# A change to a kernel

A Trainium2 kernel in raw Bass for eight cores. Each change is traced through the code before it is run; then its result is given, and at the end why.

## The inputs

From the reference program:

~~~python
D_MODEL = 1024
BATCH = 8
SEQ = 4096
DEPTH = 2
DEC_BATCH = 8
DEC_SEQ = 16
PAST_LEN = 1024
CHUNK = 64
N_EVEN = (DEPTH + 1) // 2
N_ODD = DEPTH // 2
MIX_W = D_MODEL // 2
PROJ_W = 5 * MIX_W
CONV_A_W = 31
CONV_B_W = 3
HEAD_DIM_C = 64
N_HEADS_C = MIX_W // HEAD_DIM_C
BAND_CHUNKS = 8
ATT_WINDOW = BAND_CHUNKS * CHUNK
BAND = ATT_WINDOW + CHUNK
REL_CLIP = 4 * CHUNK
SGU_CHUNK = 128
SGU_GROUPS = 4
SGU_GDIM = MIX_W // SGU_GROUPS
FFN_HIDDEN = ((8 * D_MODEL // 3 + 255) // 256) * 256
NEG_INF = -1e30
kernel_name = 'hybrid_streaming_conv_band_attn_sgu_step'
def setup_inputs(seed: int = 0) -> dict:
    key = jax.random.key(seed)
    ks = jax.random.split(key, 32)
    att_cache = min(ATT_WINDOW, PAST_LEN)
    def nrm(k, shape, scale):
        return jax.random.normal(k, shape, jnp.float32) * scale
    return {
        'x_prompt': nrm(ks[0], (BATCH, SEQ, D_MODEL), 1.0),
        'x_sample': nrm(ks[1], (DEC_BATCH, DEC_SEQ, D_MODEL), 1.0),
        'cache_conv_a': nrm(ks[2], (N_EVEN, DEC_BATCH, CONV_A_W - 1, MIX_W), 0.5),
        'cache_conv_b': nrm(ks[3], (N_EVEN, DEC_BATCH, CONV_B_W - 1, MIX_W), 0.5),
        'cache_k': nrm(ks[4], (N_ODD, DEC_BATCH, att_cache, N_HEADS_C, HEAD_DIM_C), 1.0),
        'cache_v': nrm(ks[5], (N_ODD, DEC_BATCH, att_cache, N_HEADS_C, HEAD_DIM_C), 1.0),
        'norm_mix_even': 1.0 + nrm(ks[6], (N_EVEN, D_MODEL), 0.1),
        'w_in_even': nrm(ks[7], (N_EVEN, D_MODEL, PROJ_W), D_MODEL ** -0.5),
        'conv_a_w': nrm(ks[8], (N_EVEN, CONV_A_W, MIX_W), CONV_A_W ** -0.5),
        'conv_a_b': nrm(ks[9], (N_EVEN, MIX_W), 0.01),
        'ln_a_g': 1.0 + nrm(ks[10], (N_EVEN, MIX_W), 0.1),
        'ln_a_b': nrm(ks[11], (N_EVEN, MIX_W), 0.01),
        'conv_b_w': nrm(ks[12], (N_EVEN, CONV_B_W, MIX_W), CONV_B_W ** -0.5),
        'w_out_even': nrm(ks[13], (N_EVEN, 2 * MIX_W, D_MODEL), (2 * MIX_W) ** -0.5),
        'norm_mix_odd': 1.0 + nrm(ks[14], (N_ODD, D_MODEL), 0.1),
        'w_in_odd': nrm(ks[15], (N_ODD, D_MODEL, PROJ_W), D_MODEL ** -0.5),
        'q_norm_g': 1.0 + nrm(ks[16], (N_ODD, HEAD_DIM_C), 0.1),
        'k_norm_g': 1.0 + nrm(ks[17], (N_ODD, HEAD_DIM_C), 0.1),
        'rel_bias': nrm(ks[18], (N_ODD, N_HEADS_C, 2 * REL_CLIP + 1), 0.1),
        'sgu_ln_g': 1.0 + nrm(ks[19], (N_ODD, MIX_W), 0.1),
        'sgu_ln_b': nrm(ks[20], (N_ODD, MIX_W), 0.01),
        'sgu_w': nrm(ks[21], (N_ODD, SGU_GROUPS, SGU_CHUNK, SGU_CHUNK), SGU_CHUNK ** -0.5),
        'sgu_b': 1.0 + nrm(ks[22], (N_ODD, SGU_GROUPS, SGU_CHUNK), 0.1),
        'w_out_odd': nrm(ks[23], (N_ODD, 2 * MIX_W, D_MODEL), (2 * MIX_W) ** -0.5),
        'norm_ffn': 1.0 + nrm(ks[24], (DEPTH, D_MODEL), 0.1),
        'w_gate_up': nrm(ks[25], (DEPTH, D_MODEL, 2 * FFN_HIDDEN), D_MODEL ** -0.5),
        'w_down': nrm(ks[26], (DEPTH, FFN_HIDDEN, D_MODEL), FFN_HIDDEN ** -0.5),
    }
~~~

## The kernel

This version passes the check below. Parts that the changes do not touch are left out, as marked.

~~~python
import os
from contextlib import ExitStack
import numpy as np
import concourse.bass as bass
import concourse.mybir as mybir
from concourse.bass_utils import run_bass_kernel_spmd
F32 = mybir.dt.float32
BF16 = mybir.dt.bfloat16
AF = mybir.ActivationFunctionType
ALU = mybir.AluOpType
AXX = mybir.AxisListType.X
D = 1024
TT = 512
SEQ = 4096
NS = 16
NPT = SEQ // TT
NPASS = NPT // 2
# ... lines 18 to 20 left out
G0, V0, G1, V1, C0, H0, B0, C1, H1, B1 = range(10)
OUT0, F0 = 10, 14
Q0, Q1, K0, K1, VV, SV, U0, U1 = 52, 53, 54, 55, 56, 58, 60, 61
OUT1, F1 = 62, 66
HALF = 6
NPAIR = 11
# ... lines 27 to 46 left out
UNITS = ffn_units()
# ... lines 48 to 65 left out
def unit_slots(l, u):
    base = (F0, F1)[l]
    return (base + FF[u],) if u[0] != "D" else (base + FF[u + (0,)], base + FF[u + (1,)])
def unit_blocks(l, u):
    sl = unit_slots(l, u)
    if u[0] != "D":
# ... lines 72 to 84 stand in the diff
        self.bank = {}
        self.full = False
# ... lines 87 to 89 left out
def ring_places():
# ... lines 91 to 99 left out
            owner[k] = g
        pos += size
    return place, over
PLACE, OVER = ring_places()
HALVES = [s for s in range(NSLOT) if half_blocks(s)]
def lanes_of(P):
    return (0, 1, 2) if P == 0 else (0, 1)
FFN_PART = {base + n: name[3] if name[0] == "D" else 0 for base in (F0, F1) for n, name in enumerate(FFN)}
def last_user(g):
    P, s = divmod(g, NSLOT)
# ... lines 110 to 119 left out
def build(tally):
# ... lines 121 to 133 left out
    yp = dout("yp", [NPT, 128, 8, TT]); ys = dout("ys", [128, 8, NS])
# ... lines 135 to 140 left out
    ext_b = nc.dram_tensor("ext_b", [8, 128 * 513], F32, kind="Internal")
    with ExitStack() as es:
        def sb_t(name, shape, dt):
            return es.enter_context(nc.sbuf_tensor(name, list(shape), dt))
        def up(name, *key, by=1):
            if name not in sems:
                sems[name] = es.enter_context(nc.semaphore(name))
            tally.n[name] = tally.n.get(name, 0) + by
            k = (name,) + key
            if not tally.full:
                assert k not in tally.val, k
                tally.val[k] = tally.n[name]
            return sems[name], by
        def landed(name, *key):
            if name not in sems:
                sems[name] = es.enter_context(nc.semaphore(name))
            tally.n[name] = tally.n.get(name, 0) + 16
            if not tally.full:
                tally.val[(name,) + key] = tally.n[name]
            return sems[name], 16
        def at(name, *key):
            if name not in sems:
                sems[name] = es.enter_context(nc.semaphore(name))
            if not tally.full:
                return sems[name], 1
            return sems[name], tally.val[(name,) + key]
# ... lines 167 to 169 left out
        U = [sb_t("U%d" % i, [128, 8192], F32) for i in range(2)]
        xT = [sb_t("xT%d" % i, [128, 8, TT], F32) for i in range(2)]
# ... lines 172 to 306 left out
        lanes = [prompt_lane(0), prompt_lane(1), sample_lane()]
        pair_hid = ("11", "21", "12", "22", "T2", "T3", "T4")
        def hidden(j, part):
            if part == "T1":
                if j >= HALF:
                    return bf16v(Ub[1], 14336 + (j - HALF) * 1024, 512)
                part = "12"
            pl = j % HALF
            return bf16v(Ub[pl // 3], pl % 3 * 7168 + pair_hid.index(part) * 1024, 512)
# ... lines 316 to 332 left out
        sg = {"11": lanes[0].stmp[:, 0, :], "21": lanes[0].stmp[:, 1, :], "12": lanes[1].stmp[:, 0, :], "22": lanes[1].stmp[:, 1, :]}
        def next_x(P, i, q):
            if P == 0 or q == 0:
                return lanes[i].xT[:, 2 * q:2 * q + 2, :]
            if q > 1:
                return lanes[i].xnew[:, 2 * q - 4:2 * q - 2, :]
            u = spare(P - 1, 1)[i]
            return Vbf[:, 4 * u:4 * u + 4, :].rearrange("p a b -> p (a b)").rearrange("p (a b) -> p a b", a=2)
# ... lines 341 to 367 left out
        def more(product, u, c, blocks):
            product(u, c, blocks[-1:], first=False)
        def tensor_program(e):
# ... lines 371 to 376 left out
            def take(product, *done, only=None):
                p = turn[0] % 4 if only is None else only
                turn[0] += only is None
                for s in handoff[2 * p]:
                    e.wait_ge(*at(*s))
                for s in handoff[2 * p + 1]:
                    if s not in handoff[2 * p]:
                        e.wait_ge(*at(*s))
                handoff[2 * p] = handoff[2 * p + 1] = list(done)
                tally.bank[product] = 2 * p
                return 2 * p
# ... lines 388 to 393 left out
            def proj(P, s, i, b, src, ks, ready=None, first=True, last=True, k0=0, tell=True):
                NT = lanes[i].NT
                for j, k in enumerate(ks):
                    if ready is not None:
                        e.wait_ge(*at(*ready(k)))
                    for m in range(2):
                        ins = e.matmul(ps[:, b + m, 0:NT], plain(P, s, k - k0, m), src(k),
                                       start=first and j == 0, stop=last and j == len(ks) - 1)
                if tell:
                    ins.then_inc(*up("mm", P, s, i))
            def rows(i):
                return lambda k: lanes[i].hT[:, k, :]
# ... lines 406 to 436 left out
            def layer0(P):
                for s in range(10):
                    weights(P, s)
                    p = (0, 0, 1, 1, 0, 0, 0, 1, 1, 1)[s]
                    for i in lanes_of(P):
                        done = (("sig", P, p, i), ("abuf", P, p, i), None, None, ("ccp", P, p, i), ("z", P, p, i),
# ... lines 443 to 472 left out
            def first_slot(P, r, s, done):
                weights(P, s)
                for i in (0, 1):
                    b = take(("mm", P, s, i), *done(i))
                    src = lambda k: lanes[i].hU[:, k, :]
                    proj(P, s, i, b, src, range(4), lambda k: ("hua", P, r, i, k // 2), last=False, tell=False)
                    if i == 1:
                        stat(P, r, 1)
# ... lines 481 to 497 stand in the diff
                    elif u[0] == "D" and u[2] == 0:
                        e.wait_ge(*at("hp" if c < 4 else "ht", P, l, j, PART_OF[c]))
                def product(u, c, blocks=None, first=True, last=True):
                    todo = unit_blocks(l, u) if blocks is None else blocks
                    sl, n = unit_slots(l, u)[0], UNITS.index(u) % 2
                    b = 2 * (py if c in (1, 6, 5, 3) else px if c == 2 else pz) + n
                    if first and c in (1, 2, 7):
                        grab(b, free_of(P, l, u, {1: 3, 2: 2, 7: 4}[c]))
                    if first and c in (6, 5, 3, 4):
                        e.wait_ge(*at(*seen(P, l, u, {6: 1, 5: 6, 3: 5, 4: 7}[c])))
                    ready(u, c, todo[-1][3])
                    for n, (s, nb, kb, op) in enumerate(todo):
                        o = PLACE[P * NSLOT + s] + (QUARTER[c] * nb + kb) * 128
                        rhs = hidden(op, PART_OF[c]) if u[0] == "D" else rows_of(P, l, c)[:, op, :]
                        ins = e.matmul(ps[:, b, :], ringv[:, o:o + 128], rhs, start=first and n == 0 and c in (1, 2, 7),
                                       stop=last and n == len(todo) - 1, skip_group_check=True)
                    tally.bank[("w", P, sl, c)] = b
                    if last:
                        ins.then_inc(*up("w", P, sl, c))
                def both_tiles(u):
                    sl = unit_slots(l, u)[0]
                    for i in lanes_of(P):
                        b = take(("mm", P, sl, i), ("dn", P, l, u[1], u[2], i) if u[0] == "D" else
                                 ("gate" if u[0] == "G" else "hid", P, l, u[1], i))
                        blocks = unit_blocks(l, u)
# ... lines 523 to 535 left out
                def unit_weights(u):
                    for s in unit_slots(l, u):
                        weights(P, s)
                prev = None
                for u in UNITS:
                    split = u[0] == "D" and u[1] == 1 and u[2] < 2
                    blocks = unit_blocks(l, u)
# ... lines 543 to 546 left out
                    if u == ("D", 1, 0):
                        v = ("D", 1, 1)
                        vb = unit_blocks(l, v)
                        unit_weights(u)
                        product(u, 1, blocks[:-1], last=False)
                        product(u, 2, blocks[:-1], last=False)
                        product(prev, 3)
                        product(u, 7, blocks[:-1], last=False)
                        product(prev, 4)
# ... lines 556 to 574 stand in the diff
                        if prev is not None:
                            product(prev, 4)
                        product(u, 7)
                        product(u, 5)
                    prev = u
# ... lines 580 to 582 left out
                for i in lanes_of(P):
                    done = ("dn", P, l, 1, 3, i) if P == 0 else ("res", P, 2 if l == 0 else 4, i, 3)
                    b = take(("mm", P, sb_, i), done, only=None if P == 0 else px if i == 0 else aux)
                    def src(k):
# ... lines 587 to 606 left out
            def token_major(P, s, i, half):
                done = (("vc", P, i, half) if s == VV else ("svraw",) if i == 2 else ("svn", P, i, half),) + ((("vst", half),) if s == VV and P == NPASS - 1 and i == 1 else ())
# ... lines 609 to 715 left out
            def layer1(P):
                first_slot(P, 2, Q0, lambda i: (("qev", P, Q0, i),))
# ... lines 718 to 723 stand in the diff
                        head_stat(P, s - 1, i)
                weights(P, VV)
                weights(P, VV + 1)
                for i in (0, 1):
                    token_major(P, VV, i, 0)
                    token_major(P, VV, i, 1)
                    head_stat(P, K1, i)
# ... lines 731 to 741 stand in the diff
                    if u[0] == "S" and u[2] in key_blocks(2 * P, u[1]):
                        scores(P, 0, u[1], u[2])
                    elif u[0] == "V":
# ... lines 745 to 747 left out
                    elif u[0] == "F":
# ... lines 749 to 757 left out
                            u_slot(P, f % 2, f // 2 - 2)
                        if P == 0 and f == 3:
# ... lines 760 to 765 stand in the diff
                    elif u[0] == "V":
                        values(P, 1, u[1])
                    elif u[0] == "F":
# ... lines 769 to 795 left out
        def scalar_program(e):
            def act(out, in_, func, scale=1.0, bias=None):
                if bias is None:
                    return e.activation(out=out, in_=in_, func=func, scale=scale)
                return e.activation(out=out, in_=in_, func=func, scale=scale, bias=bias)
# ... lines 801 to 815 left out
            def conv_out(P, i, p):
# ... lines 817 to 821 left out
                ins.then_inc(*up("acv", P, i, p))
                for m in range(2):
# ... lines 824 to 829 stand in the diff
                act(L.tmp, ps[:, b, 0:L.NT], AF.Square).then_inc(*up("lnsq", P, i))
                if i < 2:
                    e.wait_ge(*at("hista", P, 1))
                e.wait_ge(*at("lnvar", P, i))
# ... lines 834 to 839 stand in the diff
                        c = 2 * p + m
                        ins = act(L.aout[:, c, :], L.acv[p][:, m, :], AF.Silu, scale=vcol(VC["lag"] + c), bias=vcol(VC["lab"] + c))
                ins.then_inc(*up("aout", P, i))
            def layer0(P):
                for s in range(10):
                    p = (0, 0, 1, 1, 0, 0, 0, 1, 1, 1)[s]
                    for i in lanes_of(P):
                        L = lanes[i]
                        if s in (G0, G1):
                            e.wait_ge(*at("mm", P, s, i))
                            if s == G1:
                                e.wait_ge(*at("abuf", P, 0, i))
# ... lines 852 to 858 stand in the diff
                            b = bank("mm", P, s, i)
                            act(L.sc, ps[:, b:b + 2, 0:L.NT], AF.Copy).then_inc(*up("ccp", P, p, i))
                        elif s in (V0, V1) and i == 2:
# ... lines 862 to 870 left out
                    elif s == C0:
                        if P == 0:
                            ln_act(P, 2)
                        conv_out(P, 1, 0)
                    elif s == H0:
                        conv_out(P, 0, 1)
# ... lines 877 to 883 stand in the diff
                        squares(P, 1, i, q)
                        if i == 1 and q == 0:
                            rs_of(P, 1, 0)
            def swiglu(P, l):
                F, r = ((F0, 1), (F1, 3))[l]
                for i in lanes_of(P):
# ... lines 890 to 894 left out
                    if i < 2:
                        e.wait_ge(*at("gl", P, r, i))
                        act(L.stmp, L.stmp, AF.Silu).then_inc(*up("gate", P, l, 0, i))
                    else:
                        e.wait_ge(*at("mm", P, F, 2))
# ... lines 900 to 902 left out
                        act(L.stmp, ps[:, b:b + 2, 0:NS], AF.Silu).then_inc(*up("gate", P, l, 0, 2))
                kept = {1: rs[0][:, :], 5: rs[1][:, :]}
                order = [u for u in UNITS if u[0] != "D"]
                def keep(u, c):
# ... lines 907 to 909 left out
                    part = {1: 11, 5: 22, 6: 21}[c]
# ... lines 911 to 941 left out
                prev = None
                for u in UNITS:
                    if P > 0:
                        rest(prev, u)
                    elif u[0] == "G":
                        for i in lanes_of(P):
# ... lines 948 to 951 left out
                            act(L.stmp, ps[:, b:b + 2, 0:L.NT], AF.Silu).then_inc(*up("gate", P, l, u[1], i))
                    prev = u
# ... lines 954 to 962 left out
                elif P + 1 < NPASS:
                    for q in (2, 3, 1, 0):
                        for i in (0, 1):
                            L = lanes[i]
                            e.wait_ge(*at("x%dp%d" % (i, q), P + 1))
                            if q == 2:
# ... lines 969 to 987 stand in the diff
                    e.wait_ge(*at("qev", P, s, i))
                    src = L.qg[0]
                else:
                    e.wait_ge(*at("mm", P, s, i))
                    b = bank("mm", P, s, i)
                    src = ps[:, b:b + 2, 0:L.NT]
                act(L.sqt[s % 2], src, AF.Square).then_inc(*up("sqt", P, s, i))
            def head_rs(P, s, i):
                L = lanes[i]
                e.wait_ge(*at("hn", P, s, i))
                if s >= K0:
                    e.wait_ge(*at("qt", P, s - 2, i))
# ... lines 1000 to 1013 left out
            def gate_rs(P, i, half):
# ... lines 1015 to 1017 left out
                src = mv[0:np_, i, 2 * half:2 * half + n, 1]
# ... lines 1019 to 1107 left out
        def vector_program(e):
            def tt(out, in0, in1, op):
                return e.tensor_tensor(out=out, in0=in0, in1=in1, op=op)
# ... lines 1111 to 1116 left out
            def scale_rows(P, r, i, ks):
# ... lines 1118 to 1120 left out
                for k in ks:
                    x = next_x(P, i, k // 2)[:, k % 2, :] if r == 0 else L.xT[:, k, :]
                    stt(L.hT[:, k, :], L.rs[:, :], vcol(NORM_G[r] + k), x, ALU.mult, ALU.mult).then_inc(*up("h", P, r, i, k))
            def residual(P, r, i, q, product):
                L = lanes[i]
                e.wait_ge(*at("mm", *product))
                b = bank("mm", *product)
                x2 = L.xT[:, 2 * q:2 * q + 2, :]
                tt(x2, ps[:, b:b + 2, 0:L.NT], x2, ALU.add).then_inc(*up("res", P, r, i, q))
            def unscaled(P, r, i):
                L = lanes[i]
# ... lines 1132 to 1139 stand in the diff
                b = bank("mm", P, s, i)
                c2 = slice(2 * p, 2 * p + 2)
                if i == 2:
                    e.wait_ge(*at("sst", 0))
                    tt(L.sab[:, c2, 30:30 + NS], ps[:, b:b + 2, 0:NS], L.sc, ALU.mult).then_inc(*up("abuf", P, p, 2))
                    e.wait_ge(*at("abuf", P, p, 2))
                    for m in range(2):
# ... lines 1147 to 1149 left out
                        tt(L.prod, bcast(L.sab[:, c, 0:NS], [[1, NS], [1, 31]]), bcast(L.cawT[:, c:c + 1], [[0, NS], [4, 31]]),
                           ALU.mult).then_inc(*up("sprod", c))
                        e.wait_ge(*at("sprod", c))
                        e.tensor_reduce(out=L.acv[p][:, m, :], in_=L.prod, axis=AXX, op=ALU.add).then_inc(*up("sred", c))
# ... lines 1154 to 1179 left out
            def gated_rows(P, p, i):
# ... lines 1181 to 1199 left out
            def b_rows(P, p, i):
                L = lanes[i]
                s = B0 if p == 0 else B1
                e.wait_ge(*at("mm", P, s, i))
                e.wait_ge(*at("c3", P, p, i, 2, 1))
                b = bank("mm", P, s, i)
                tt(L.cat2[:, 2 * p:2 * p + 2, :], ps[:, b:b + 2, 0:L.NT], L.sc, ALU.mult).then_inc(*up("cat", P, p, i))
            def conv_cast(P, i, p):
                L = lanes[i]
                e.wait_ge(*at("acv", P, i, p))
                e.tensor_copy(out=L.xbf[p], in_=L.acv[p]).then_inc(*up("xbf", P, i, p))
            def ln_dve(P, i):
                L = lanes[i]
                e.wait_ge(*at("lnsq", P, i))
                b = bank("lnmm", P, i)
                stt(L.tmp, ps[:, b + 1, 0:L.NT], 1.0, L.tmp, ALU.mult, ALU.subtract).then_inc(*up("lnvar", P, i))
                mean = bcast(ps[:, b, 0:L.NT], [[0, 2], [1, L.NT]])
# ... lines 1217 to 1252 stand in the diff
                residual(P, r, 1, 1, (P, base + 1, 1))
                scale_rows(P, r, 0, (0, 1, 2, 3))
# ... lines 1255 to 1261 left out
            def swiglu(P, l):
                F, r = ((F0, 1), (F1, 3))[l]
                def gate_late(i):
                    L = lanes[i]
                    e.wait_ge(*at("mm", P, F, i))
                    if i == 0:
                        e.wait_ge(*at("rs", P, r, 0))
                    b = bank("mm", P, F, i)
                    tt(L.stmp, ps[:, b:b + 2, :], bcast(L.rs[:, :], [[0, 2], [1, TT]]), ALU.mult).then_inc(*up("gl", P, r, i))
                def hid_sample(s, j):
                    S = lanes[2]
                    e.wait_ge(*at("mm", P, s, 2))
                    e.wait_ge(*at("gate", P, l, j, 2))
                    b = bank("mm", P, s, 2)
                    tt(S.hid[:, 2 * j:2 * j + 2, :], ps[:, b:b + 2, 0:NS], S.stmp, ALU.mult).then_inc(*up("hid", P, l, j, 2))
                def sum_rows(t):
                    if t == 3:
                        e.wait_ge(*at("h", P, r, 1, 7))
                        a, b, op = hT[1][:, 4:8, :], hT[1][:, 0:4, :], ALU.subtract
                    else:
                        e.wait_ge(*at("xt", P, l, 3))
                        a, b, op = row_sums(P, l, 3), hT[0][:, 0:4, :], ALU.add
                    tt(row_sums(P, l, t), a, b, op).then_inc(*up("xt", P, l, t))
# ... lines 1285 to 1291 stand in the diff
                    e.wait_ge(*at("w", P, sl, c))
                    e.wait_ge(*at("cp", P, sl, k))
                    if u[0] == "G":
# ... lines 1295 to 1304 stand in the diff
                    e.wait_ge(*at("sl", P, unit_slots(l, ("G", j))[0], 12))
                    tt(hidden(j, "12"), ps[:, bank("w", P, sl, 3), :], sg["12"], ALU.mult).then_inc(*up("hp", P, l, j, "12"))
                def add(u, part):
                    sl, hf, q = unit_slots(l, u)[0], u[1], u[2]
                    c = {11: 2, 22: 7, 12: 3, 21: 4}.get(part, part)
                    i, m = {1: (0, 0), 11: (0, 0), 6: (0, 1), 21: (0, 1), 5: (1, 1), 22: (1, 1), 12: (1, 0)}[part]
                    e.wait_ge(*at("w", P, sl, c))
                    if part in (11, 21, 22):
# ... lines 1313 to 1324 stand in the diff
                    for i in lanes_of(P):
                        L = lanes[i]
                        e.wait_ge(*at("mm", P, s, i))
# ... lines 1328 to 1348 stand in the diff
                        continue
                    e.wait_ge(*at("mm", P, F + 1, i))
# ... lines 1351 to 1356 stand in the diff
                        add(u, 5)
                        add(u, 22)
                    elif u is not None:
                        join(u, 22)
                    if then is not None and not late:
# ... lines 1362 to 1370 left out
                    if then is not None and then[0] == "D" and not late:
                        add(then, 6)
                    if u is None:
                        return
                    if u[0] == "D":
# ... lines 1376 to 1385 stand in the diff
                    s = F + FF[("D", 1, 3, 1)]
                    e.wait_ge(*at("mm", P, s, i))
                    b = bank("mm", P, s, i)
                    x2 = lanes[i].xT[:, 6:8, :]
                    tt(x2, ps[:, b:b + 2, :], x2, ALU.add).then_inc(*up("res", P, 2 if l == 0 else 4, i, 3))
                    if l == 0:
                        unscaled(P, 2, i)
                prev = None
                for u in UNITS + [None]:
                    if P > 0:
                        rest(prev, u)
                    elif u is not None and u[0] == "U":
                        sl, j = unit_slots(l, u)[0], u[1]
                        for i in (0, 1):
                            e.wait_ge(*at("mm", P, sl, i))
                            e.wait_ge(*at("gate", P, l, j, i))
                            b = bank("mm", P, sl, i)
                            tt(hidden_two(j, i), ps[:, b:b + 2, :], lanes[i].stmp, ALU.mult).then_inc(*up("hid", P, l, j, i))
# ... lines 1404 to 1406 left out
                    prev = u
# ... lines 1408 to 1428 left out
            def head_out(P, s, i):
# ... lines 1430 to 1443 left out
                if P == 0 and s == K0 and i == 0:
                    last = max(n for n in range(len(HALVES)) if HALVES[n] < F1)
# ... lines 1446 to 1452 left out
                    e.tensor_copy(out=out, in_=kf).then_inc(*up("kt", P, s, i))
# ... lines 1454 to 1615 left out
        def gpsimd_program(e):
# ... lines 1617 to 1625 left out
            def sums(g):
# ... lines 1627 to 1642 left out
                e.dma_start(out=scr[n][:, 3 * nb * 128:7 * nb * 128].rearrange("p (a b) -> p a b", a=4),
                            in_=room[:, :, 0:nb * 128]).then_inc(*landed("scr%d" % (n % 4), n))
            def sum_rows(P, l):
                r = 1 if l == 0 else 3
                e.wait_ge(*at("h", P, r, 1, 3))
                both(row_sums(P, l, 1), hT[1][:, 0:4, :], hT[0][:, 0:4, :], ALU.subtract, "xtp", P, l, 1)
                e.wait_ge(*at("xt", P, l, 2))
                both(row_sums(P, l, 4), hT[0][:, 4:8, :], row_sums(P, l, 2), ALU.subtract, "xtp", P, l, 4)
            def sum_hidden(P, l, j):
                e.wait_ge(*(at("hp", P, l, j, "12") if j > 0 else at("hid", P, l, 0, 1)))
                both(hidden(j, "T3"), hidden(j, "22"), hidden(j, "12"), ALU.subtract, "ht", P, l, j, "T3")
                both(hidden(j, "T2"), hidden(j, "T3"), hidden(j, "11"), ALU.add, "ht", P, l, j, "T2")
                both(hidden(j, "T1"), hidden(j, "12"), hidden(j, "11"), ALU.subtract, "ht", P, l, j, "T1")
                if j > 0:
                    e.wait_ge(*at("hp", P, l, j, "21"))
# ... lines 1658 to 1663 stand in the diff
                        ins = e.affine_select(out=swm[:, k, :], in_=swT[:, k, :], pattern=[[1, 128]], compare_op=ALU.is_ge, fill=0.0,
                                              base=0, channel_multiplier=-1)
                    ins.then_inc(*up("swm"))
                    latest[0] = ("swm",)
                if g == 18:
                    e.dma_start(out=Vb[:, 8:12, :], in_=cv.rearrange("(a p) n -> p a n", p=128)).then_inc(*landed("cvl", 0))
                    e.dma_start(out=kT[:, :, 1024:1536], in_=ck[:, :, :]).then_inc(*landed("cvl", 0))
                if g == 24:
                    e.wait_ge(*at("exb", 0))
                    for jb in range(3):
                        for par in range(2):
                            src = bass.AP(tensor=ext_b, offset=par * 128 * 513 + 127 + (2 - jb) * 128,
                                          ap=[[512, 128], [2 * 128 * 513, 4], [1, 128]])
                            e.dma_start(out=Tb[:, jb, par * 4:(par + 1) * 4, :], in_=src).then_inc(*landed("tb", 0))
# ... lines 1678 to 1710 left out
        def sync_program(e):
# ... lines 1712 to 1722 left out
            S = lanes[2]
# ... lines 1724 to 1728 left out
            for P in range(NPASS):
                for p in (0, 1):
                    for i in (0, 1):
# ... lines 1732 to 1735 left out
                        for s in range(4):
                            for j in range(4):
                                n = 2 * 544 - 8 * s
                                src = L.abuf.rearrange("p a b -> p (a b)")[32 * j:32 * j + 32, 1088 * p + 8 * s:1088 * p + 8 * s + n]
# ... lines 1740 to 1758 left out
                if P == NPASS - 1:
# ... lines 1760 to 1764 left out
                    e.dma_start(out=cbp[:, :, :], in_=hist_b[:, :, 0:2]).then_inc(*landed("outa", 0))
                    L = lanes[1]
                    for p in (0, 1):
                        e.wait_ge(*at("kt", P, K0 + p, 1))
                        e.dma_start(out=kp[:, 2 * p:2 * p + 2, :], in_=L.qg[p]).then_inc(*landed("outk", 1))
                    for half in (0, 1):
                        e.wait_ge(*at("vst", half))
                        e.dma_start(out=vp.rearrange("(a p) n -> p a n", p=128)[:, 2 * half:2 * half + 2, :],
                                    in_=L.vst[half]).then_inc(*landed("outv", 1))
                if P + 1 < NPASS:
# ... lines 1775 to 1778 left out
                    e.wait_ge(*(at("w", P, unit_slots(1, ("U", NPAIR - 1))[0], 5) if P > 0 else at("mm", 0, unit_slots(1, ("U", HALF))[0], 1)))
                    for i in (0, 1):
                        load_x(P + 1, i, 1)
                if P == 0:
# ... lines 1783 to 1812 stand in the diff
                tensor_program(e)
            @block.scalar
# ... lines 1815 to 1832 left out
def kernel(x_prompt, x_sample, cache_conv_a, cache_conv_b, cache_k, cache_v,
# ... lines 1834 to 1854 left out
    for layer in range(2):
# ... lines 1856 to 1863 left out
        for name in FFN:
# ... lines 1865 to 1871 left out
            hf, q, part = name[1:]
# ... lines 1873 to 1877 left out
    rows = [np.asarray(a).reshape(-1, 128) for a in (norm_mix_even[0], norm_mix_odd[0], norm_ffn, conv_a_b[0], ln_a_g[0], ln_a_b[0],
                                                      conv_b_w[0], sgu_ln_g[0], sgu_ln_b[0])]
    for g in (q_norm_g[0], k_norm_g[0]):
        rows.append(np.tile(np.asarray(g), 2).reshape(1, 128))
# ... lines 1882 to 1916 left out
~~~

## The check

Each version is built for the chip and then run in the instruction-level simulator with its race detector on. The run must end, and the outputs must be finite and agree with the reference within bounds. A version can fail by a data race, a semaphore race, a deadlock, NaN or inf, wrong values, a read of memory that it has not written, or a refusal by the build. The simulator fills memory that was never written with NaN and refuses most reads of bytes that still belong to an earlier tile.

## Change 1, to the kernel above

~~~diff
--- before.py
+++ after.py
@@ -72,13 +72,13 @@
         return [(sl[0], 4, k, k) for k in range(4)]
     j0 = HALF * u[1]
     return [(sl[(j - j0) // 3], half_blocks(sl[(j - j0) // 3]), (j - j0) % 3, j) for j in range(j0, NPAIR if u[1] else HALF)]
-ATT_A = (("S", 0, 0), ("S", 0, 1), ("F", 0), ("S", 0, 2), ("S", 0, 3), ("S", 0, 4), ("F", 1), ("S", 1, 0), ("S", 1, 1), ("S", 1, 2),
-         ("F", 2), ("S", 1, 3), ("S", 1, 4), ("V", 0), ("F", 3), ("S", 2, 0), ("S", 2, 1), ("S", 2, 2), ("F", 4), ("S", 2, 3),
-         ("S", 2, 4), ("V", 1), ("F", 5), ("S", 3, 0), ("S", 3, 1), ("S", 3, 2), ("F", 6), ("S", 3, 3), ("S", 3, 4), ("V", 2),
-         ("F", 7), ("V", 3))
-ATT_B = (("S", 0, 0), ("S", 0, 1), ("S", 0, 2), ("S", 0, 3), ("F", 0), ("S", 0, 4), ("S", 1, 0), ("S", 1, 1), ("S", 1, 2), ("V", 0),
-         ("S", 1, 3), ("S", 1, 4), ("F", 1), ("S", 2, 0), ("S", 2, 1), ("S", 2, 2), ("V", 1), ("S", 2, 3), ("S", 2, 4), ("F", 2),
-         ("S", 3, 0), ("S", 3, 1), ("S", 3, 2), ("V", 2), ("S", 3, 3), ("S", 3, 4), ("F", 3), ("V", 3))
+ATT_A = (("S", 0, 0), ("S", 0, 1), ("F", 0), ("S", 0, 2), ("S", 0, 3), ("F", 1), ("S", 0, 4), ("S", 1, 0), ("F", 2), ("S", 1, 1),
+         ("S", 1, 2), ("S", 1, 3), ("S", 1, 4), ("F", 3), ("V", 0), ("S", 2, 0), ("S", 2, 1), ("S", 2, 2), ("S", 2, 3), ("S", 2, 4),
+         ("F", 4), ("V", 1), ("S", 3, 0), ("S", 3, 1), ("S", 3, 2), ("S", 3, 3), ("S", 3, 4), ("F", 5), ("V", 2), ("F", 6),
+         ("V", 3), ("F", 7))
+ATT_B = (("S", 0, 0), ("S", 0, 1), ("S", 0, 2), ("S", 0, 3), ("S", 0, 4), ("F", 0), ("V", 0), ("S", 1, 0), ("S", 1, 1), ("S", 1, 2),
+         ("S", 1, 3), ("S", 1, 4), ("F", 1), ("V", 1), ("S", 2, 0), ("S", 2, 1), ("S", 2, 2), ("S", 2, 3), ("S", 2, 4), ("F", 2),
+         ("V", 2), ("S", 3, 0), ("S", 3, 1), ("S", 3, 2), ("S", 3, 3), ("S", 3, 4), ("F", 3), ("V", 3))
 class Tally:
     def __init__(self):
         self.val = {}
@@ -481,17 +481,19 @@
                         if P == 0:
                             stat(P, r, 2)
                     proj(P, s, i, b, src, range(4, 8), lambda k: ("hua", P, r, i, 2) if k < 6 else ("hub", P, r, i, k), first=False)
-                if P == 0:
-                    b = take(("mm", P, s, 2), *done(2))
-                    proj(P, s, 2, b, rows(2), range(8), lambda k: ("h", P, r, 2, k))
+            def first_sample(P, r, s, done):
+                b = take(("mm", P, s, 2), done)
+                proj(P, s, 2, b, rows(2), range(8), lambda k: ("h", P, r, 2, k))
             def swiglu(P, l):
                 F, r = ((F0, 1), (F1, 3))[l]
-                first_slot(P, r, F, lambda i: (("gl", P, r, i),) if i < 2 else (("gate", P, l, 0, i),))
+                first_slot(P, r, F, lambda i: (("gl", P, r, i),))
                 weights(P, F + 1)
                 for i in lanes_of(P):
+                    if i == 2:
+                        first_sample(P, r, F, ("gate", P, l, 0, 2))
                     b = take(("mm", P, F + 1, i), ("hid", P, l, 0, i))
                     proj(P, F + 1, i, b, rows(i), range(8), (lambda k: ("h", P, r, i, k)) if i < 2 else None)
-                py, px, pz, aux = (turn[0] % 4, (turn[0] + 1) % 4, (turn[0] + 2) % 4, (turn[0] + 3) % 4)
+                py, px, pz, aux = ((turn[0] + 1) % 4, (turn[0] + 2) % 4, turn[0] % 4, (turn[0] + 3) % 4)
                 def ready(u, c, j):
                     if u == ("G", 1) and c > 3:
                         e.wait_ge(*at("xt" if c > 5 else "xtp", P, l, {4: 4, 5: 1, 6: 2, 7: 3}[c]))
@@ -556,19 +558,23 @@
                         more(product, u, 1, blocks)
                         unit_weights(v)
                         product(v, 1, vb[:-1], last=False)
-                        product(v, 2, vb[:-1], last=False)
+                        more(product, u, 7, blocks)
                         more(product, u, 2, blocks)
                         product(u, 6)
-                        more(product, u, 7, blocks)
+                        product(v, 7, vb[:-1], last=False)
+                        product(u, 5)
+                        more(product, v, 1, vb)
+                        product(v, 2)
+                        more(product, v, 7, vb)
+                    elif split:
+                        product(prev, 3)
+                        product(u, 6)
+                        product(prev, 4)
                         product(u, 5)
                     else:
-                        if not split:
-                            unit_weights(u)
-                            product(u, 1)
-                            product(u, 2)
-                        else:
-                            more(product, u, 1, blocks)
-                            more(product, u, 2, blocks)
+                        unit_weights(u)
+                        product(u, 1)
+                        product(u, 2)
                         if prev is not None:
                             product(prev, 3)
                         product(u, 6)
@@ -718,6 +724,8 @@
                 for s in (Q1, K0, K1):
                     weights(P, s)
                     for i in lanes_of(P):
+                        if s == Q1 and i == 2:
+                            first_sample(P, 2, Q0, ("qev", P, Q0, 2))
                         b = take(("mm", P, s, i), ("qev", P, s, i))
                         proj(P, s, i, b, rows(i), range(8), (lambda k: ("h", P, 2, i, k)) if s == Q1 and i < 2 else None)
                     for i in lanes_of(P):
@@ -731,11 +739,8 @@
                 if P == 0:
                     token_major(P, VV, 2, 0)
                     head_stat(P, K1, 2)
-                for i in (0, 1):
-                    e.wait_ge(*at("kt", P, K1, i))
-                    e.wait_ge(*at("kt", P, K0, i))
-                    e.wait_ge(*at("qt", P, Q1, i))
-                    e.wait_ge(*at("qt", P, Q0, i))
+                e.wait_ge(*at("kt", P, K1, 0))
+                e.wait_ge(*at("qt", P, Q1, 0))
                 if P == 0:
                     e.wait_ge(*at("tbz"))
                 for u in ATT_A:
@@ -760,6 +765,8 @@
                             token_major(P, SV, 2, 0)
                         if P == 0 and f in (5, 7):
                             u_slot(P, 2, f // 2 - 2)
+                e.wait_ge(*at("kt", P, K1, 1))
+                e.wait_ge(*at("qt", P, Q1, 1))
                 for u in ATT_B:
                     if u[0] == "S" and u[2] in key_blocks(2 * P + 1, u[1]):
                         scores(P, 1, u[1], u[2])
@@ -824,6 +831,9 @@
                     ins = act(L.sqc[p][:, m, :], ps[:, b + m, :], AF.Square, bias=vcol(VC["cab"] + 2 * p + m))
                 ins.then_inc(*up("sqc", P, i, p))
             def ln_act(P, i):
+                ln_factor(P, i)
+                ln_gate(P, i)
+            def ln_factor(P, i):
                 L = lanes[i]
                 e.wait_ge(*at("lnmm", P, i))
                 b = bank("lnmm", P, i)
@@ -834,6 +844,8 @@
                 act(L.rs[:, :], L.tmp, AF.Ln, bias=eps5[:, 0:1]).then_inc(*up("lnln", P, i))
                 e.wait_ge(*at("lnln", P, i))
                 act(L.rs[:, :], L.rs[:, :], AF.Exp, scale=-0.5).then_inc(*up("lnrs", P, i))
+            def ln_gate(P, i):
+                L = lanes[i]
                 for p in range(2):
                     e.wait_ge(*at("lnmul", P, i, p))
                     for m in range(2):
@@ -852,7 +864,7 @@
                             b = bank("mm", P, s, i)
                             act(L.sc, ps[:, b:b + 2, 0:L.NT], AF.Sigmoid).then_inc(*up("sig", P, p, i))
                             if s == G0 and i == 1 and P > 0:
-                                move_x(P, 3)
+                                move_x(P)
                         elif s in (C0, C1):
                             e.wait_ge(*at("mm", P, s, i))
                             e.wait_ge(*at(*(("abuf", P, 1, i) if s == C0 else ("cat", P, 0, i))))
@@ -877,7 +889,9 @@
                     elif s == B0:
                         ln_act(P, 0)
                         conv_out(P, 1, 1)
-                ln_act(P, 1)
+                    elif s == C1:
+                        ln_factor(P, 1)
+                ln_gate(P, 1)
             def out0(P):
                 for i in lanes_of(P):
                     for q in range(4):
@@ -969,19 +983,13 @@
                                 sl = unit_slots(1, ("U", NPAIR - 1))[0]
                                 e.wait_ge(*(at("w", P, sl, 4) if P > 0 else at("mm", P, sl, 1)))
                             act(L.sq[0][:, 2 * q:2 * q + 2, :], next_x(P + 1, i, q), AF.Square).then_inc(*up("sq", P + 1, 0, i, q))
-                        if q == 1:
-                            move_x(P + 1, 1)
-                    move_x(P + 1, 2)
                     rs_of(P + 1, 0, 0)
                     rs_of(P + 1, 0, 1)
-            def move_x(P, q):
+            def move_x(P):
                 for i in (0, 1):
-                    if q < 3:
-                        e.wait_ge(*(at("rd", P - 1, unit_slots(1, ("D", 1, q))[0], 21 if i == 0 else 12) if P > 1 else
-                                    at("dn", 0, 1, 1, q, i)))
-                    else:
-                        e.wait_ge(*at("y%d" % i, P - 1, 3))
-                    act(lanes[i].xT[:, 2 * q:2 * q + 2, :], next_x(P, i, q), AF.Copy).then_inc(*up("xcp", P, i, q))
+                    e.wait_ge(*at("y%d" % i, P - 1, 3))
+                    for q in (1, 2, 3):
+                        act(lanes[i].xT[:, 2 * q:2 * q + 2, :], next_x(P, i, q), AF.Copy).then_inc(*up("xcp", P, i, q))
             def head_sq(P, s, i):
                 L = lanes[i]
                 if s == Q0 and i < 2:
@@ -1132,8 +1140,8 @@
                 e.wait_ge(*at(*added(P, r, i, 3)))
                 for k in (6, 7):
                     ts(L.hU[:, k, :], L.xT[:, k, :], vcol(NORM_G[r] + k), None, ALU.mult).then_inc(*up("hub", P, r, i, k))
-            def conv_rows(P, p, i):
-                L = lanes[i]
+            def conv_rows(P, second, i):
+                L, p = lanes[i], int(second)
                 s = V0 if p == 0 else V1
                 e.wait_ge(*at("mm", P, s, i))
                 e.wait_ge(*at("sig", P, p, i))
@@ -1217,36 +1225,41 @@
                 for p in range(2):
                     ins = tt(L.acv[p], L.acv[p], mean, ALU.subtract)
                 ins.then_inc(*up("lnsub", P, i))
+            def ln_scale(P, i):
+                L = lanes[i]
                 e.wait_ge(*at("lnrs", P, i))
                 e.wait_ge(*at("lnsub", P, i))
                 rs2 = bcast(L.rs[:, :], [[0, 2], [1, L.NT]])
                 for p in range(2):
                     tt(L.acv[p], L.acv[p], rs2, ALU.mult).then_inc(*up("lnmul", P, i, p))
             def layer0(P):
-                for s in range(10):
-                    p = (0, 0, 1, 1, 0, 0, 0, 1, 1, 1)[s]
+                for s in (G0, V0, G1, V1):
                     for i in lanes_of(P):
                         if s in (V0, V1):
-                            conv_rows(P, p, i)
+                            conv_rows(P, s == V1, i)
                             if i == 2:
-                                conv_cast(P, 2, p)
-                        elif s in (H0, H1):
-                            gated_rows(P, p, i)
-                        elif s in (B0, B1):
-                            b_rows(P, p, i)
-                    if s == V1:
-                        conv_cast(P, 0, 0)
-                    elif s == C0:
-                        if P == 0:
-                            ln_dve(P, 2)
-                        conv_cast(P, 1, 0)
-                    elif s == H0:
-                        conv_cast(P, 0, 1)
-                    elif s == B0:
-                        ln_dve(P, 0)
-                        conv_cast(P, 1, 1)
-                    elif s == H1:
-                        ln_dve(P, 1)
+                                conv_cast(P, 2, int(s == V1))
+                conv_cast(P, 0, 0)
+                if P == 0:
+                    ln_dve(P, 2)
+                    ln_scale(P, 2)
+                conv_cast(P, 1, 0)
+                for i in lanes_of(P):
+                    gated_rows(P, 0, i)
+                conv_cast(P, 0, 1)
+                for i in lanes_of(P):
+                    b_rows(P, 0, i)
+                ln_dve(P, 0)
+                ln_scale(P, 0)
+                conv_cast(P, 1, 1)
+                ln_dve(P, 1)
+                gated_rows(P, 1, 0)
+                b_rows(P, 1, 0)
+                for i in lanes_of(P)[1:]:
+                    gated_rows(P, 1, i)
+                for i in lanes_of(P)[1:]:
+                    b_rows(P, 1, i)
+                ln_scale(P, 1)
             def out_rest(P, r, base):
                 unscaled(P, r, 0)
                 residual(P, r, 1, 0, (P, base, 1))
@@ -1285,7 +1298,7 @@
                 kept = {11: rs[0][:, :], 22: rs[1][:, :]}
                 order = [u for u in UNITS if u[0] != "D"]
                 sum_of = {11: (2, 1), 22: (7, 5), 21: (4, 6)}
-                def join(u, part):
+                def join(u, part, then=True):
                     sl, j = unit_slots(l, u)[0], u[1]
                     c, k = sum_of[part]
                     old = lanes[order.index(u) % 2].u2 if part == 21 else kept[part]
@@ -1295,10 +1308,14 @@
                         e.wait_ge(*(at("hp", P, l, j - 1, str(part)) if j > 1 else at("hid", P, l, 0, 1)))
                     dst = sg[str(part)] if u[0] == "G" else old
                     tt(dst, ps[:, bank("w", P, sl, c), :], old, ALU.add).then_inc(*up("ea", P, sl, part))
-                    if u[0] == "U":
-                        e.wait_ge(*at("ea", P, sl, part))
-                        e.wait_ge(*at("sl", P, unit_slots(l, ("G", j))[0], part))
-                        tt(hidden(j, str(part)), old, sg[str(part)], ALU.mult).then_inc(*up("hp", P, l, j, str(part)))
+                    if u[0] == "U" and then:
+                        times(u, part)
+                def times(u, part):
+                    sl, j = unit_slots(l, u)[0], u[1]
+                    old = lanes[order.index(u) % 2].u2 if part == 21 else kept[part]
+                    e.wait_ge(*at("ea", P, sl, part))
+                    e.wait_ge(*at("sl", P, unit_slots(l, ("G", j))[0], part))
+                    tt(hidden(j, str(part)), old, sg[str(part)], ALU.mult).then_inc(*up("hp", P, l, j, str(part)))
                 def gated(u):
                     sl, j = unit_slots(l, u)[0], u[1]
                     e.wait_ge(*at("w", P, sl, 3))
@@ -1313,12 +1330,9 @@
                         e.wait_ge(*at("rd", P, sl, {11: 1, 21: 6, 22: 5}[part]))
                     x = lanes[i].xT[:, 2 * q + m, :]
                     out = x
-                    if l == 1 and hf == 1 and part > 6:
+                    if l == 1 and hf == 1 and q == 0 and part > 6:
                         out = lanes[i].yst[:, m, :]
-                        if q > 0:
-                            e.wait_ge(*at("yq%d%d" % (i, m), P, q - 1))
-                        else:
-                            e.wait_ge(*at("hp", P, l, NPAIR - 1, "21"))
+                        e.wait_ge(*at("hp", P, l, NPAIR - 1, "21"))
                     tt(out, ps[:, bank("w", P, sl, c), :], x, ALU.add).then_inc(*up("rd", P, sl, part))
                 def add_both(u):
                     s, hf, q = unit_slots(l, u)[-1] if u == ("D", 1, 3) else unit_slots(l, u)[0], u[1], u[2]
@@ -1328,21 +1342,16 @@
                         b = bank("mm", P, s, i)
                         x2 = L.xT[:, 2 * q:2 * q + 2, :]
                         out = x2
-                        if l == 1 and hf == 1 and q < 3 and i < 2:
+                        if l == 1 and hf == 1 and q == 0 and i < 2:
                             out = L.yst
-                            if q > 0:
-                                e.wait_ge(*at("yq%d0" % i, P, q - 1))
                         tt(out, ps[:, b:b + 2, 0:L.NT], x2, ALU.add).then_inc(*up("dn", P, l, hf, q, i))
                         if l == 0 and u == ("D", 1, 3) and i < 2:
                             unscaled(P, 2, i)
                 gate_late(0)
                 scale_rows(P, r, 1, range(8))
-                if P > 0:
-                    sum_rows(3)
-                    sum_rows(2)
-                gate_late(1)
                 if P == 0:
                     scale_rows(P, r, 2, range(8))
+                    gate_late(1)
                 for i in lanes_of(P):
                     if i == 2:
                         hid_sample(F + 1, 0)
@@ -1351,6 +1360,10 @@
                     e.wait_ge(*at("gate", P, l, 0, i))
                     b = bank("mm", P, F + 1, i)
                     tt(hidden_two(0, i), ps[:, b:b + 2, :], lanes[i].stmp, ALU.mult).then_inc(*up("hid", P, l, 0, i))
+                    if i == 0 and P > 0:
+                        sum_rows(3)
+                        sum_rows(2)
+                        gate_late(1)
                 def rest(u, then):
                     late = then == ("D", 1, 0)
                     if u is not None and u[0] == "D":
@@ -1376,10 +1389,13 @@
                         if then is None:
                             last_rows(0)
                         add(u, 21)
+                    elif late:
+                        join(u, 21, False)
+                        add(then, 1)
+                        times(u, 21)
                     else:
                         join(u, 21)
                     if late:
-                        add(then, 1)
                         add(then, 11)
                         add(then, 6)
                 def last_rows(i):
@@ -1658,6 +1674,8 @@
                 both(hidden(j, "T4"), hidden(j, "21"), hidden(j, "T2"), ALU.subtract, "ht", P, l, j, "T4")
             done = set()
             for g in range(NPASS * NSLOT):
+                if g in (1, 2):
+                    e.wait_ge(*at("x%dp3" % (g - 1), 0))
                 if g == 3:
                     e.wait_ge(*at("cst2", 0))
                     for k in range(4):
@@ -1783,30 +1801,33 @@
                     for q in range(4):
                         for i in (0, 1):
                             e.wait_ge(*at("dn", P, 1, 1, q, i))
-                            src = lanes[i].yst if q < 3 else lanes[i].xT[:, 6:8, :]
-                            e.dma_start(out=yp[i, :, 2 * q:2 * q + 2, :], in_=src).then_inc(*landed("yq%d0" % i if q < 3 else "y%d" % i, P, q))
+                            src = lanes[i].yst if q == 0 else lanes[i].xT[:, 2 * q:2 * q + 2, :]
+                            e.dma_start(out=yp[i, :, 2 * q:2 * q + 2, :], in_=src).then_inc(*landed("y%d" % i if q else "yq%d0" % i, P, q))
                             if q == 0:
                                 load_x(1, i, 0)
                     e.wait_ge(*at("dn", 0, 1, 1, 3, 2))
                     e.dma_start(out=ys[:, :, :], in_=S.xT).then_inc(*landed("sy", 0))
                     continue
-                for q, part in ((0, 11), (0, 22), (1, 11), (0, 12), (0, 21), (1, 22), (2, 11), (1, 12), (1, 21), (2, 22), (2, 12), (3, 0),
-                                (2, 21), (3, 1)):
+                for q, part in ((0, 11), (0, 22), (0, 12), (0, 21), (1, 12), (1, 21), (2, 12), (3, 0), (2, 21), (3, 1)):
                     if q == 3:
                         e.wait_ge(*at("res", P, 4, part, 3))
                         e.dma_start(out=yp[2 * P + part, :, 6:8, :], in_=lanes[part].xT[:, 6:8, :]).then_inc(*landed("y%d" % part, P, 3))
                         continue
                     i, m = {11: (0, 0), 21: (0, 1), 12: (1, 0), 22: (1, 1)}[part]
                     e.wait_ge(*at("rd", P, unit_slots(1, ("D", 1, q))[0], part))
-                    e.dma_start(out=yp[2 * P + i, :, 2 * q + m, :], in_=lanes[i].yst[:, m, :]).then_inc(*landed("yq%d%d" % (i, m), P, q))
-                    if q == 0 and part in (12, 21) and P + 1 < NPASS:
+                    if q > 0:
+                        e.dma_start(out=yp[2 * P + i, :, 2 * q:2 * q + 2, :],
+                                    in_=lanes[i].xT[:, 2 * q:2 * q + 2, :]).then_inc(*landed("y%d" % i, P, q))
+                        continue
+                    e.dma_start(out=yp[2 * P + i, :, m, :], in_=lanes[i].yst[:, m, :]).then_inc(*landed("yq%d%d" % (i, m), P, 0))
+                    if part in (12, 21) and P + 1 < NPASS:
                         load_x(P + 1, i, 0)
             for k in (("souta", 0), ("soutk", 0), ("svst", 0), ("svout", 0), ("sy", 0), ("outa", 0), ("outk", 1), ("outv", 1)):
                 e.wait_ge(*at(*k))
             for i in (0, 1):
                 e.wait_ge(*at("y%d" % i, NPASS - 1, 3))
                 for m in (0, 1):
-                    e.wait_ge(*at("yq%d%d" % (i, m), NPASS - 1, 2))
+                    e.wait_ge(*at("yq%d%d" % (i, m), NPASS - 1, 0))
         with nc.Block() as block:
             @block.tensor
             def _(e):
~~~

### Trace

1. The hunks, in order.
 - `ATT_A`/`ATT_B`: reordered units.
 - `first_slot` loses the sample lane; new `first_sample`. `py, px, pz` rotate over pairs of PSUM banks.
 - Tensor `D` units: partial products of `("D",1,0)` and `("D",1,1)` reordered.
 - `layer1` tensor: sample Q0 moves into the Q1 loop. The `kt`/`qt` waits shrink to lane 0 before `ATT_A` and lane 1 before `ATT_B`.
 - Scalar: `ln_act` splits into `ln_factor` and `ln_gate`. `move_x` copies q = 1, 2, 3 at G0, behind one wait on `y%d`.
 - Vector: `conv_rows` argument, `ln_scale` split, `layer0` unrolled, `join`/`times` split, `yst` kept for q = 0 only, sums and gates moved.
 - GpSimd: waits on `x0p3`, `x1p3` at g = 1, 2.
 - Sync: output rows q = 1, 2 go straight from `xT`, counted on `y%d`; the `yq` semaphores serve q = 0 only.

2. Attention order. Does either tuple lose a unit? `ATT_A` keeps 20 S, 4 V and F 0..7; `ATT_B` keeps 20 S, 4 V and F 0..3. Each V h follows S h 0..4. Nothing is dropped.

3. Removed waits. `e.wait_ge(*at("kt", P, K0, i))` and its `qt` Q0 twin are gone. `up` counts one running total per name. If K0 is issued before K1 on one engine, the later total covers the earlier one. The printed `tensor_copy(...).then_inc(*up("kt", P, s, i))` is such an increment; the calling order of `head_out` is left out. Lane 1 scores are covered by the two waits placed before `ATT_B`.

4. `first_sample`. `take(("mm", P, s, 2), done)` passes one key, and `("gate", P, l, 0, 2)` and `("qev", P, Q0, 2)` are keys of that form. For Q0 in pass 0 the takes run Q0/0, Q0/1, Q1/0, Q1/1, then Q0/2, which reuses the pair of Q0/0 and waits for `qev` of Q0/0. That asks for no later work, so no cycle appears in these lines.

5. The FFN opening. For P > 0, vector does `gate_late(0)`, the rows of lane 1, `hid` of lane 0, then the sums and `gate_late(1)`. Could tensor need `gl` of lane 1 before `mm` of F+1 lane 0? The first slot and F+1 take four successive pairs, so F+1 lane 0 does not reuse lane 1's pair. In pass 0, `gate_late(1)` precedes the loop. Closed.

6. `join` and `times`. With `late`, vector does `join(u, 21, False)`, `add(then, 1)`, `times(u, 21)`, then `add(then, 11)`. Part 11 of q = 0 waits for `("hp", P, l, NPAIR - 1, "21")`, which `times` has already raised. `add(then, 1)` waits for product 1 of `("D",1,0)`, ahead of which tensor runs `product(prev, 4)` and `more(product, u, 1, blocks)`. The hidden part that product 1 needs comes from `PART_OF`, which is left out, so that point is not closed from print.

7. Norm split. `ln_factor(P, 1)` now sits after C1, and vector calls `ln_dve(P, 1)` before `gated_rows(P, 1, 0)`. The place of the tensor product behind `lnmm` for lane 1 is left out. Scalar has already raised every `ccp` for C1 by then, so banks held by C1 are free. `ln_scale(P, 1)` raises `lnmul` before `ln_gate(P, 1)` needs it. No cycle follows from the print.

8. GpSimd's two waits ask for pass-0 input loads only; their issue lines are left out.

9. Rows q = 1, 2 now end in `xT`. Does a store see both halves m? For lane 1 the store waits for `rd` part 12, for lane 0 part 21. In `rest`, `add(u, 5)` and `add(u, 22)` come early and `add(u, 21)` last, on one strict FIFO vector queue with one running `rd` count. Part 21 covers lane 0; the line that adds part 12 is left out, but 22 is issued at the start of `rest`.

10. The count on `y0`. Pass 0 stores q = 1, 2, 3 in order for lane 0, so y0 gets 16, 32, 48 and `("y0", 0, 3)` is 48. `move_x(1)` waits for 48, which is every increment so far. Good.

11. Passes 1 to 3 use the list ending `(1, 12), (1, 21), (2, 12), (3, 0), (2, 21), (3, 1)`. For q = 3, `part` is the lane. Lane 0 therefore stores q = 1, then q = 3, then q = 2. `landed` adds 16 each time and records the total at that point. In pass 1: q = 1 gives 64, q = 3 gives 80, q = 2 gives 96. So `("y0", 1, 3)` is 80, although three stores are under way. Lane 1 stores 1, 2, 3, so its value is 96.

12. Is the order of lane 0 forced elsewhere? Vector does `last_rows(0)` before `add(u, 21)` when `then is None`, so `res` for lane 0 comes first, and q = 2 is stored after it. The list agrees with that.

13. What can meet `y0 >= 80`? The three stores of pass 1 all add to y0, and no wait stands between one store's completion and the next store's issue. The Trainium skill's page on DMA states that completion is not FIFO per issuing engine, and that two DMAs in flight on one semaphore can fill each other's count. So 80 can be met by q = 1 and q = 3, by q = 1 and q = 2, by q = 3 and q = 2, or by a mix of engine increments.

14. What depends on it? `move_x(2)` waits for `("y0", 1, 3)` and then writes `lanes[0].xT[:, 2 * q:2 * q + 2, :]` for q = 1, 2, 3. The q = 2 store may still be reading `xT[:, 4:6, :]`, or, if its increments stood in, the q = 3 store may still be reading `xT[:, 6:8, :]` or the q = 1 store `xT[:, 2:4, :]`. Does the preceding `mm` wait of G0 close it? That product reads rows made from `next_x`, not from the stores, so no printed line does. The deleted code waited for `rd` of q = 1, 2 and let the stores read `yst`, so it had no such read.

15. The final wait repeats it. For P = 3, `e.wait_ge(*at("y%d" % i, NPASS - 1, 3))` on lane 0 leaves one of three stores uncounted, and the old wait on `yq` of q = 2 is now on q = 0.

16. Weighing. The faulty wait in `move_x(2)` is reached on every schedule: its value, 80, lies inside a group of three unordered increments that ends at 96. The wait comes before the write to `xT`, so the ambiguous semaphore wait should be met first; the read/write race on `xT` is its consequence and the nearest alternative. Values may even come out right by timing. The forecast is a semaphore race on `y0`.

Verdict before the run: it fails with a semaphore race (chance of passing: 6 in 100).

### Result

The version failed with a semaphore race.

~~~text
SemaphoreRace: Activation (I-23067) waits for semaphore $202 y0 >= 80, which can be met by SP (I-33091) (incremented it to 64), SP (I-33095) (incremented it to 80) and also by SP (I-33095) (incremented it to 80), SP (I-33097) (incremented it to 96): on hardware the wait may pass after either.
~~~

## Trying a fix

Steps 11 and 13 found this: SP I-33091, I-33095 and I-33097 are the lane 0 stores q = 1, 3, 2, counted at 64, 80 and 96. A repair must record `("y0", P, 3)` last; reordering the list also serves the final wait.

~~~diff
--- before.py
+++ after.py
@@ -1809,5 +1809,5 @@
                     e.dma_start(out=ys[:, :, :], in_=S.xT).then_inc(*landed("sy", 0))
                     continue
-                for q, part in ((0, 11), (0, 22), (0, 12), (0, 21), (1, 12), (1, 21), (2, 12), (3, 0), (2, 21), (3, 1)):
+                for q, part in ((0, 11), (0, 22), (0, 12), (0, 21), (1, 12), (1, 21), (2, 12), (2, 21), (3, 0), (3, 1)):
                     if q == 3:
                         e.wait_ge(*at("res", P, 4, part, 3))
~~~

Lane 0 now counts 64, 80, 96 in pass 1, and the wait asks for 96, every increment issued so far; lane 1 is unchanged. The sync queue waits for `rd` part 21 before `res` of lane 0, but vector issues both without waiting for either store, so no cycle shows. The remaining risk is a second fault behind the first, in the moved waits, the unrolled norm order or the reuse of `yst`, parts of which are left out. Chance of passing: 77 in 100.

The patched version passed the check.

The run confirms that, with lane 0's q = 3 store moved behind q = 2, `("y0", P, 3)` is the full total for `move_x` and for the final wait; it was not run on a chip. The patch cures the fault and gives up issuing q = 3 ahead of q = 2. The cause's "A repair must record `("y0", P, 3)` last" is too strong: with the old list, a wait that names lane 0's q = 2 total for passes 1 to 3 would serve too (in pass 0 the q = 3 total is the full one).

## Why change 1 failed

The deciding rule stands on the Trainium skill's DMA page: DMAs in flight on one semaphore can fill each other's count, so of the counts on that semaphore only the total of all of them shows that each has landed. Before the change, `y%d` gained one store per lane in each pass, while q = 0, 1, 2 read `yst` and counted on `yq`.

A run of the failing version on the chip could go wrong: `move_x` could overwrite `xT` slices that a store is still reading. Not run.

The trace in hindsight. The forecast was right. Steps 11 and 13 decided it, and both hold. Step 9's "Part 21 covers lane 0" rests on the left-out lines that place part 11 for q = 1 and 2; `add(then, 6)` is printed ahead of `add(u, 21)`, and all `rd` increments share one running count. Step 15's second fault is real in the printed lines, and the patched version's new store order mends that wait too. Steps 3, 6, 7, 8 and 9 rested on left-out lines, and steps 4 and 5 count the takes without the left-out body of `stat`; the patched version keeps those hunks and passes the check, which settles their doubts for the simulator only.

To carry over. When DMA stores are moved onto a shared semaphore, list their issue order per semaphore and check that each wait counts every increment that can arrive before it, whatever index the store has. An uncounted increment is safe when it is ordered after the wait or after the increments that the wait counts.
